# A change to a kernel

A Trainium2 kernel in Tile. Each change is traced through the code before it is run; then its result is given, and at the end why.

## The inputs

From the reference program:

~~~python
D_MODEL = 1024
BATCH = 1
SEQ = 256
DEPTH = 2
N_MIXERS = 4
HEAD_DIM = 64
Q_BLOCK = 128
D_FF = 2816
EPS = 1e-6
NEG = -1e30
FORCE = 1e9
NSA_HQ = 16
NSA_HKV = 4
CMP_BLOCK = 32
CMP_STRIDE = 16
CMP_HIDDEN = 256
SEL_BLOCK = 64
SEL_TOPK = 16
NSA_WINDOW = 512
NSA_IN = NSA_HQ * HEAD_DIM + 6 * NSA_HKV * HEAD_DIM + 3 * NSA_HQ
DIFF_H = 8
DIFF_IN = 3 * DIFF_H * 2 * HEAD_DIM
GDN_H = 8
GDN_DK = 128
GDN_DV = 128
GDN_CONV = 4
GDN_CHUNK = 64
GDN_QKV = GDN_H * (2 * GDN_DK + GDN_DV)
GDN_IN = GDN_QKV + 2 * GDN_H + GDN_H * GDN_DV
SWA_HQ = 16
SWA_HKV = 4
SWA_WINDOW = 128
SWA_IN = (SWA_HQ + 2 * SWA_HKV) * HEAD_DIM
kernel_name = "hybrid_nsa_diff_gdn_swa_macaron"
f32 = jnp.float32
~~~

The reference program's inputs, by name, type and shape:

~~~text
x: float32 [1, 256, 1024]
ffn1_norm: float32 [2, 1024]
ffn1_w_in: float32 [2, 1024, 5632]
ffn1_w_out: float32 [2, 2816, 1024]
mix_norm: float32 [2, 1024]
ffn2_norm: float32 [2, 1024]
ffn2_w_in: float32 [2, 1024, 5632]
ffn2_w_out: float32 [2, 2816, 1024]
nsa_w_in: float32 [1, 1024, 2608]
nsa_w_out: float32 [1, 1024, 1024]
nsa_q_norm: float32 [1, 64]
nsa_k_norm: float32 [1, 3, 64]
nsa_cmp_pos: float32 [1, 2, 32, 64]
nsa_cmp_w1: float32 [1, 2, 2048, 256]
nsa_cmp_w2: float32 [1, 2, 256, 64]
diff_w_in: float32 [1, 1024, 3072]
diff_w_out: float32 [1, 1024, 1024]
diff_q_norm: float32 [1, 64]
diff_k_norm: float32 [1, 64]
diff_lambda: float32 [1, 4, 64]
diff_subln: float32 [1, 128]
gdn_w_in: float32 [0, 1024, 4112]
gdn_w_out: float32 [0, 1024, 1024]
gdn_conv_w: float32 [0, 4, 3072]
gdn_a_log: float32 [0, 8]
gdn_dt_bias: float32 [0, 8]
gdn_o_norm: float32 [0, 128]
swa_w_in: float32 [0, 1024, 1536]
swa_w_out: float32 [0, 1024, 1024]
swa_q_norm: float32 [0, 64]
swa_k_norm: float32 [0, 64]
swa_sinks: float32 [0, 16]
~~~

## The kernel

This version passes the check below.

~~~python
import math
from contextlib import ExitStack
import numpy as np
import concourse.bass as bass
import concourse.tile as tile
from concourse import mybir
from concourse._compat import with_exitstack
F32 = mybir.dt.float32
F32R = mybir.dt.float32r
I32 = mybir.dt.int32
AF = mybir.ActivationFunctionType
ALU = mybir.AluOpType
AX = mybir.AxisListType
P = 128
D = 1024
S = 256
KT = D // P
FF = 2816
NPAIR = FF // 256
EPS = 1e-6
DH = 64
HQ = 16
HKV = 4
NCMP = 16
BIG = 1e35
C_ID = 0
C_DP = 128
C_DC = 384
C_SL = 416
C_HM = 432
C_RV = 440
C_W = 442
def _shape_constants():
    c = np.zeros((P, C_W), np.float32)
    c[:, C_ID:C_ID + P] = np.eye(P)
    t = np.arange(P)[:, None]
    s = np.arange(256)[None, :]
    c[:, C_DP:C_DP + 256] = np.where(s <= t + P, t + P - s, BIG)
    c[:, C_SL:C_SL + HQ] = 2.0 ** (-8.0 * np.arange(1, HQ + 1) / HQ)
    n = np.arange(NCMP)[None, :]
    for tb in range(2):
        dist = (tb * P + t) - (16 * n + 31)
        c[:, C_DC + tb * NCMP:C_DC + (tb + 1) * NCMP] = np.where((dist >= 0) & (n < NCMP - 1), dist, BIG)
        c[:, C_RV + tb] = (tb * P + t[:, 0] >= 31)
    for h in range(8):
        c[h * NCMP:(h + 1) * NCMP, C_HM + h] = 1.0
    return c
class Stream:
    def __init__(self, nc, wp, rb, sb):
        self.nc, self.wp, self.chunks = nc, wp, []
        self.rb, self.ahead = rb, sb - 1
        self.raw, self.split = {}, {}
        self.nl = self.ns = self.i = 0
        self.done = 0
        self.eager = True
        self.pool = 0
    def _load(self):
        i = self.nl
        raw = self.wp["raw"].tile([P, 2048], F32, tag="raw", name=f"raw{i}")
        self.chunks[i][2](raw)
        self.raw[i] = raw
        self.nl += 1
    def _piece(self, step):
        i = self.ns
        _, w, _, split = self.chunks[i]
        raw = self.raw[i]
        if split:
            if self.done == 0:
                self.split[i] = (self.wp["hi"].tile([P, 2048], F32R, tag="hi", name=f"whi{i}"),
                                 self.wp["lo"].tile([P, 2048], F32R, tag="lo", name=f"wlo{i}"))
            hi, lo = self.split[i]
            a, b = self.done, min(w, self.done + step)
            self.nc.scalar.copy(hi[:, a:b], raw[:, a:b])
            m = b - int((b - a) * self.pool) // 64 * 64
            self.nc.vector.tensor_tensor(lo[:, a:m], raw[:, a:m], hi[:, a:m].bitcast(F32), op=ALU.subtract)
            if m < b:
                self.nc.gpsimd.tensor_tensor(lo[:, m:b], raw[:, m:b], hi[:, m:b].bitcast(F32), op=ALU.subtract)
            self.done = b
        else:
            self.split[i] = (raw, None)
            self.done = w
        if self.done == w:
            self.raw.pop(i)
            self.ns += 1
            self.done = 0
        self.loads()
    def loads(self):
        while self.nl < min(len(self.chunks), self.ns + self.rb):
            self._load()
    def pump(self, n=1, step=2048):
        self.loads()
        while n > 0 and self.ns < min(len(self.chunks), self.i + self.ahead):
            self._piece(step)
            n -= 1
    def next(self, key):
        i = self.i
        assert self.chunks[i][0] == key, (self.chunks[i][0], key)
        while self.ns <= i:
            self._piece(2048)
        self.i += 1
        if self.eager:
            self.pump(99)
        return self.split.pop(i)
@with_exitstack
def trunk_kernel(ctx, tc, x, ffn1_norm, ffn1_w_in, ffn1_w_out, mix_norm, ffn2_norm, ffn2_w_in, ffn2_w_out,
                 nsa_w_in, nsa_w_out, nsa_q_norm, nsa_k_norm, nsa_cmp_pos, nsa_cmp_w1, nsa_cmp_w2,
                 diff_w_in, diff_w_out, diff_q_norm, diff_k_norm, diff_lambda, diff_subln, consts, out):
    nc = tc.nc
    pool = lambda name, bufs, **kw: ctx.enter_context(tc.tile_pool(name=name, bufs=bufs, **kw))
    cp = pool("cp", 1)
    xp = pool("xp", 1)
    wp = {k: pool("w" + k, 3) for k in ("raw", "hi", "lo")}
    wk = pool("wk", 2)
    bp = pool("bp", 1)
    tp = pool("tp", 2)
    pp = pool("pp", 1, space=bass.MemoryType.PSUM)
    B = [pp.tile([P, 512], F32, name=f"bank{i}") for i in range(8)]
    uid = [0]
    def nm(s):
        uid[0] += 1
        return f"{s}_{uid[0]}"
    def t8(name, dt=F32):
        return bp.tile([P, 2048], dt, tag="t8", bufs=5, name=nm(name))
    def t2(name, w=512, dt=F32):
        return wk.tile([P, 512], dt, tag="t2", bufs=8, name=nm(name))[:, :w]
    def t3(name, w=768):
        return wk.tile([P, 768], F32, tag="t3", bufs=4, name=nm(name))[:, :w]
    def tiny(name, w):
        return tp.tile([P, 32], F32, tag="tiny", bufs=24, name=nm(name))[:, :w]
    def halves(ap, n):
        return ap.rearrange("p (a b) -> p a b", a=n)
    x_nat = t8("xnat").rearrange("p (b d) -> p b d", b=2)
    xsrc = x[0].rearrange("(b p) d -> p b d", p=P)
    cst = cp.tile([P, C_W], F32, name="cst")
    rows_a = cp.tile([48, P], F32, name="rows_a")
    rows_b = cp.tile([40, P], F32, name="rows_b")
    gcol = cp.tile([P, 96], F32, name="gcol")
    w2sb = cp.tile([P, 2, 2, DH], F32, name="w2sb")
    lam = cp.tile([P, 256], F32, name="lam")
    gk = cp.tile([P, 4], F32, name="gk")
    gsub = cp.tile([P, 1], F32, name="gsub")
    nlam = cp.tile([P, 1], F32, name="nlam")
    POOLN = nc.vector
    lam_init = 0.8 - 0.6 * math.exp(-0.3)
    ident = cst[:, C_ID:C_ID + P]
    dp = cst[:, C_DP:C_DP + 256]
    distc = cst[:, C_DC:C_DC + 32].rearrange("p (b n) -> p b n", b=2)
    slopes = cst[:, C_SL:C_SL + HQ]
    hmask = cst[:, C_HM:C_HM + 8]
    rowv = cst[:, C_RV:C_RV + 2]
    ones = cp.tile([P, 2], F32, name="ones")
    W = Stream(nc, wp, 3, 3)
    def src_cols(key, w, k0, nk, ranges):
        tot = sum(r[1] for r in ranges)
        def fn(raw):
            v = raw[:, :nk * tot].rearrange("p (k f) -> p k f", k=nk)
            o = 0
            for c0, wd in ranges:
                nc.sync.dma_start(v[:, :, o:o + wd],
                                  w[k0 * P:(k0 + nk) * P, c0:c0 + wd].rearrange("(k p) f -> p k f", p=P))
                o += wd
        W.chunks.append((key, nk * tot, fn, True))
    def src_w1(kv, i0):
        def fn(raw):
            v = raw.rearrange("p (i f) -> p i f", i=8)
            for c in range(2):
                r0 = (16 * c + i0) * DH
                nc.sync.dma_start(v[c * DH:(c + 1) * DH],
                                  nsa_cmp_w1[0, kv, r0:r0 + 8 * DH, :].rearrange("(i d) f -> d i f", d=DH))
        W.chunks.append(("w1", 2048, fn, False))
    def plan_ffn(w_in, w_out):
        for p in range(NPAIR):
            for k0 in (0, 4):
                src_cols("in", w_in, k0, 4, [(256 * p, 256), (FF + 256 * p, 256)])
            if p:
                src_cols("out", w_out, 2 * (p - 1), 2, [(0, D)])
        src_cols("out", w_out, 2 * (NPAIR - 1), 2, [(0, D)])
    def plan_proj(key, w, ranges, split):
        k0 = 0
        for nk in split:
            src_cols(key, w, k0, nk, ranges)
            k0 += nk
    def plan_op(w, order):
        for half, hg in order:
            src_cols("op%d%d" % (half, hg), w, 4 * hg, 4, [(512 * half, 512)])
    def first_chunk(raw):
        v = raw.rearrange("p (k c f) -> p k c f", k=4, c=2)
        for k0 in (0, 2):
            for c in range(2):
                nc.sync.dma_start(v[:, k0:k0 + 2, c, :], ffn1_w_in[0, k0 * P:(k0 + 2) * P, c * FF:c * FF + 256].rearrange("(k p) f -> p k f", p=P))
            if k0 == 0:
                nc.sync.dma_start(x_nat[:, :, 512:], xsrc[:, :, 512:])
    plan_ffn(ffn1_w_in[0], ffn1_w_out[0])
    W.chunks[0] = W.chunks[0][:2] + (first_chunk, True)
    wi = nsa_w_in[0]
    plan_proj("kc", wi, [(1024, 512)], (4, 4))
    plan_proj("k", wi, [(1536, 256), (2048, 256)], (4, 4))
    for kv in range(2):
        src_cols("q0", wi, 4 * kv, 4, [(0, 512)])
        src_w1(kv, 0)
        src_w1(kv, 8)
    plan_proj("v", wi, [(1792, 256), (2304, 304)], (3, 3, 2))
    plan_proj("q1", wi, [(512, 512)], (4, 4))
    plan_op(nsa_w_out[0], ((0, 0), (1, 0), (0, 1), (1, 1)))
    plan_ffn(ffn2_w_in[0], ffn2_w_out[0])
    plan_ffn(ffn1_w_in[1], ffn1_w_out[1])
    for key, c0 in (("dk0", 1024), ("dq0", 0), ("dv0", 2048), ("dk1", 1536), ("dq1", 512), ("dv1", 2560)):
        plan_proj(key, diff_w_in[0], [(c0, 512)], (4, 4))
    plan_op(diff_w_out[0], ((0, 0), (1, 0), (0, 1), (1, 1)))
    plan_ffn(ffn2_w_in[1], ffn2_w_out[1])
    nc.sync.dma_start(cst[:, :P], consts[:, :P])
    nc.sync.dma_start(x_nat[:, :, :512], xsrc[:, :, :512])
    nc.scalar.dma_start(rows_a[0:16, :], ffn1_norm.rearrange("l (k p) -> (l k) p", p=P))
    nc.vector.memset(ones, 1.0)
    xT = xp.tile([P, KT, S], F32, name="xT")
    def setup_late():
        for i, g in enumerate((mix_norm, ffn2_norm)):
            nc.sync.dma_start(rows_a[16 + 16 * i:32 + 16 * i, :], g.rearrange("l (k p) -> (l k) p", p=P))
        nc.sync.dma_start(cst[:, P:], consts[:, P:])
        for c in range(2):
            cs = slice(c * DH, (c + 1) * DH)
            nc.sync.dma_start(rows_b[0:1, cs], nsa_q_norm)
            nc.sync.dma_start(rows_b[1:4, cs], nsa_k_norm[0])
            nc.sync.dma_start(rows_b[4:5, cs], diff_q_norm)
            nc.sync.dma_start(rows_b[5:6, cs], diff_k_norm)
            for kv in range(2):
                nc.sync.dma_start(rows_b[8 + 16 * kv:24 + 16 * kv, cs], nsa_cmp_pos[0, kv, 16 * c:16 * c + 16, :])
        nc.sync.dma_start(rows_b[6:7, :], diff_subln)
        nc.sync.dma_start(rows_b[7:8, :], diff_subln)
        nc.sync.dma_start(w2sb, nsa_cmp_w2[0].rearrange("v (c p) d -> p v c d", p=P))
        nc.sync.dma_start(lam, bass.AP(tensor=diff_lambda.tensor, offset=diff_lambda.offset, ap=[[0, P], [1, 256]]))
    def setup_late2(b):
        nc.tensor.transpose(b[:, :48], rows_a, ident[:48, :48])
        nc.vector.tensor_copy(gcol[:, 16:48], b[:, 16:48])
        nc.tensor.transpose(b[:, 64:104], rows_b, ident[:40, :40])
        nc.vector.tensor_copy(gcol[:, 48:88], b[:, 64:104])
        nc.vector.tensor_scalar(gk[:, :3], gcol[:, 49:52], gcol[:, 48:49], -0.125, op0=ALU.mult, op1=ALU.mult)
        nc.vector.tensor_scalar(gk[:, 3:4], gcol[:, 53:54], gcol[:, 52:53], -0.125, op0=ALU.mult, op1=ALU.mult)
        nc.vector.tensor_scalar(gsub, gcol[:, 54:55], 1.0 - lam_init, None, op0=ALU.mult)
    posT = gcol[:, 56:88].rearrange("p (v i) -> p v i", v=2)
    def make_lambda():
        lpr = t2("lpr", 128)
        for c in range(2):
            nc.vector.tensor_tensor(lpr[:, c * DH:(c + 1) * DH], lam[:, 2 * c * DH:(2 * c + 1) * DH],
                                    lam[:, (2 * c + 1) * DH:(2 * c + 2) * DH], op=ALU.mult)
        lsum = tiny("lsum", 2)
        nc.vector.tensor_reduce(lsum, halves(lpr, 2), axis=AX.X, op=ALU.add)
        lexp = tiny("lexp", 2)
        nc.scalar.activation(lexp, lsum, AF.Exp)
        nc.vector.scalar_tensor_tensor(nlam, lexp[:, 1:2], -lam_init, lexp[:, 0:1], op0=ALU.add, op1=ALU.subtract)
    def rsqrt(h, n, out=None, np_=P, eng=None):
        eng = eng or nc.vector
        y, a = out if out is not None else tiny("ry", n)[:np_], tiny("ra", n)[:np_]
        nc.vector.tensor_scalar(a.bitcast(I32), h.bitcast(I32), 1, None, op0=ALU.logical_shift_right)
        nc.vector.tensor_scalar(y.bitcast(I32), a.bitcast(I32), -1, 0x5F3759DF - 0x00400000 + 0x40000000, op0=ALU.mult, op1=ALU.add)
        for _ in range(3):
            eng.tensor_tensor(a, y, y, op=ALU.mult)
            eng.tensor_tensor(a, a, h, op=ALU.mult)
            eng.scalar_tensor_tensor(y, a, 1.5, y, op0=ALU.add, op1=ALU.mult)
        return y
    class Norm:
        def __init__(self, g0):
            self.g0 = g0
            self.hi = xp.tile([P, KT, S], F32R, tag="xhi", name=nm("xhi"))
            self.lo = xp.tile([P, KT, S], F32R, tag="xlo", name=nm("xlo"))
            self.acc = xp.tile([P, 512], F32, tag="acc", bufs=1, name=nm("acc"))
        def bank(self, b, src=None):
            for k in (2 * b, 2 * b + 1):
                g = gcol[:, self.g0 + k:self.g0 + k + 1]
                nc.scalar.activation(self.hi[:, k, :], xT[:, k, :] if src is None else src[:, k - 2 * b], AF.Copy, scale=g)
                nc.vector.scalar_tensor_tensor(self.lo[:, k, :], xT[:, k, :], g, self.hi[:, k, :].bitcast(F32),
                                               op0=ALU.mult, op1=ALU.subtract)
            xb = xT[:, 2 * b:2 * b + 2, :].rearrange("p k t -> p (k t)")
            sq = self.acc if b == 0 else t2("sq")
            if src is None:
                nc.scalar.activation(sq, xb, AF.Square)
            else:
                nc.gpsimd.tensor_tensor(sq, xb, xb, op=ALU.mult)
            if b:
                nc.gpsimd.tensor_tensor(self.acc, self.acc, sq, op=ALU.add)
        def rms(self, ps):
            for tb in range(2):
                for c in range(2):
                    nc.tensor.matmul(ps[:, 2 * tb:2 * tb + 2], self.acc[:, c * S + tb * P:c * S + (tb + 1) * P], ones,
                                     start=(tb == 0 and c == 0), stop=c == 1, skip_group_check=True)
            v = tiny("v", 2)
            nc.vector.tensor_scalar(v, halves(ps[:, 0:4], 2)[:, :, 0], -0.5 / D, -0.5 * EPS, op0=ALU.mult, op1=ALU.add)
            self.r = xp.tile([P, 2], F32, tag="rcol", bufs=2, name=nm("rcol"))
            rsqrt(v, 2, self.r)
        def bcast(self, pb):
            for tb in range(2):
                nc.tensor.matmul(pb[:, tb * P:(tb + 1) * P], self.r[:, tb:tb + 1].to_broadcast([P, P]), ident,
                                 start=tb == 0, stop=True, skip_group_check=True)
            self.rb = xp.tile([P, S], F32, tag="rb", bufs=1, name=nm("rb"))
            nc.vector.tensor_copy(self.rb, pb[:, :S])
    def mm3(ps, wh, wl, xh, xl, start, stop):
        nc.tensor.matmul(ps, wh, xh, start=start, stop=False, skip_group_check=True)
        nc.tensor.matmul(ps, wh, xl, start=False, stop=False, skip_group_check=True)
        nc.tensor.matmul(ps, wl, xh, start=False, stop=stop, skip_group_check=True)
    def residual_bank(b, scale, nxt):
        xb = xT[:, 2 * b:2 * b + 2, :].rearrange("p k t -> p (k t)")
        nc.vector.scalar_tensor_tensor(xb, B[b], scale, xb, op0=ALU.mult, op1=ALU.add)
        nxt.bank(b)
    def ffn(nrm, nxt_g, last=False, first=False):
        hbuf = {}
        xn = None
        def stage1(p):
            gs = [B[4 + 2 * (p % 2)], B[5 + 2 * (p % 2)]]
            for half in range(2):
                hi, lo = W.next("in")
                hv = hi.rearrange("p (k c f) -> p k c f", k=4, c=2)
                lv = lo.rearrange("p (k c f) -> p k c f", k=4, c=2)
                for kk in range(4):
                    k = half * 4 + kk
                    for j in range(2):
                        for c in range(2):
                            mm3(gs[j][:, c * S:(c + 1) * S], hv[:, kk, c, j * P:(j + 1) * P], lv[:, kk, c, j * P:(j + 1) * P],
                                nrm.hi[:, k, :], nrm.lo[:, k, :], k == 0 and c == 0, k == KT - 1)
                    if p == 0 and k == 6:
                        nrm.rms(B[0])
                    if p == 1 and k == 1:
                        nrm.bcast(B[1])
                        evac(0)
        def evac(p):
            gs = [B[4 + 2 * (p % 2)], B[5 + 2 * (p % 2)]]
            hh = halves(t2("hh", 512, F32R), 2)
            hl = halves(t2("hl", 512, F32R), 2)
            ab = [t2("ab"), t2("ab")]
            sh = [t2("sh"), t2("sh")]
            for j in range(2):
                nc.vector.tensor_tensor(halves(ab[j], 2), halves(gs[j], 2), nrm.rb[:, None, :].to_broadcast([P, 2, S]), op=ALU.mult)
            for j in range(2):
                nc.scalar.activation(sh[j][:, :S], ab[j][:, :S], AF.Silu)
            for j in range(2):
                nc.vector.tensor_tensor(sh[j][:, S:], sh[j][:, :S], ab[j][:, S:], op=ALU.mult)
            for j in range(2):
                nc.scalar.copy(hh[:, j, :], sh[j][:, S:])
            for j in range(2):
                nc.vector.tensor_tensor(hl[:, j, :], sh[j][:, S:], hh[:, j, :].bitcast(F32), op=ALU.subtract)
            hbuf[p] = (hh, hl)
        def stage2(p, nxt=None):
            hh, hl = hbuf.pop(p)
            hi, lo = W.next("out")
            hv = hi.rearrange("p (j d) -> p j d", j=2)
            lv = lo.rearrange("p (j d) -> p j d", j=2)
            end = p == NPAIR - 1
            if last:
                for tb in range(2):
                    for ch in range(2):
                        yb = B[2 * tb + ch]
                        for j in range(2):
                            mm3(yb, hh[:, j, tb * P:(tb + 1) * P], hl[:, j, tb * P:(tb + 1) * P],
                                hv[:, j, ch * 512:(ch + 1) * 512], lv[:, j, ch * 512:(ch + 1) * 512],
                                p == 0 and j == 0, end and j == 1)
                        if end:
                            yo = t2("yo")
                            nc.vector.scalar_tensor_tensor(yo, yb, 0.5, xn[:, tb, ch * 512:(ch + 1) * 512],
                                                           op0=ALU.mult, op1=ALU.add)
                            nc.sync.dma_start(out[0, tb * P:(tb + 1) * P, ch * 512:(ch + 1) * 512], yo)
                return
            for d in range(KT):
                for j in range(2):
                    mm3(B[d // 2][:, (d % 2) * S:(d % 2 + 1) * S], hv[:, j, d * P:(d + 1) * P], lv[:, j, d * P:(d + 1) * P],
                        hh[:, j, :], hl[:, j, :], p == 0 and j == 0 and d % 2 == 0, end and j == 1)
                if end and d % 2:
                    residual_bank(d // 2, 0.5, nxt)
        for p in range(NPAIR):
            stage1(p)
            if p:
                evac(p)
            if p == NPAIR - 1 and first:
                setup_late2(B[4 + 2 * ((p + 1) % 2)])
            if p == 0 and last:
                xn = t8("xn").rearrange("p (b d) -> p b d", b=2)
                for tb in range(2):
                    for ch in range(2):
                        pt = B[2 + ch]
                        for kk in range(4):
                            nc.tensor.transpose(pt[:, kk * P:(kk + 1) * P], xT[:, ch * 4 + kk, tb * P:(tb + 1) * P], ident)
                        nc.scalar.copy(xn[:, tb, ch * 512:(ch + 1) * 512], pt)
            if p == 2 and first:
                setup_late()
            if p:
                stage2(p - 1)
        if last:
            stage2(NPAIR - 1)
            return None
        nxt = Norm(nxt_g)
        stage2(NPAIR - 1, nxt)
        return nxt
    def proj(key, nrm, segs, split):
        tot = sum(sg[1] for sg in segs[0])
        k = 0
        for nk in split:
            hi, lo = W.next(key)
            hv = hi[:, :nk * tot].rearrange("p (k f) -> p k f", k=nk)
            lv = lo[:, :nk * tot].rearrange("p (k f) -> p k f", k=nk)
            for kk in range(nk):
                for tb in range(2):
                    o = 0
                    for ps, w, opens in segs[tb]:
                        mm3(ps, nrm.hi[:, k, tb * P:(tb + 1) * P], nrm.lo[:, k, tb * P:(tb + 1) * P],
                            hv[:, kk, o:o + w], lv[:, kk, o:o + w], k == 0 and opens, k == KT - 1)
                        o += w
                yield k
                k += 1
    def full(b):
        return [[(B[b], 512, True)], [(B[b + 1], 512, True)]]
    def qk_norm(b, nrm, r2, outs):
        ss = tiny("ss", 16)
        for tb in range(2):
            sq = t2("qsq")
            nc.scalar.activation(sq, B[b + tb], AF.Square)
            nc.vector.tensor_reduce(ss[:, tb * 8:(tb + 1) * 8], halves(sq, 8), axis=AX.X, op=ALU.add)
        v = tiny("qv", 16)
        for tb in range(2):
            nc.vector.tensor_scalar(v[:, tb * 8:(tb + 1) * 8], ss[:, tb * 8:(tb + 1) * 8], r2[:, tb:tb + 1], -0.5 * EPS,
                                    op0=ALU.mult, op1=ALU.add)
        y = rsqrt(v, 16, eng=POOLN)
        for tb in range(2):
            nc.vector.tensor_scalar(y[:, tb * 8:(tb + 1) * 8], y[:, tb * 8:(tb + 1) * 8], nrm.r[:, tb:tb + 1], None, op0=ALU.mult)
            nc.vector.tensor_tensor(halves(outs[tb], 8), halves(B[b + tb], 8),
                                    y[:, tb * 8:(tb + 1) * 8].unsqueeze(2).to_broadcast([P, 8, DH]), op=ALU.mult)
    def r2_of(nrm):
        r2 = xp.tile([P, 2], F32, tag="r2", bufs=2, name=nm("r2"))
        nc.vector.tensor_tensor(r2, nrm.r, nrm.r, op=ALU.mult)
        nc.vector.tensor_scalar(r2, r2, -0.5 / DH, None, op0=ALU.mult)
        return r2
    def bias_tile(slope):
        b = wk.tile([P, 256], F32, tag="bias", bufs=3, name=nm("bias"))
        nc.gpsimd.tensor_scalar(b, dp, slope, None, op0=ALU.mult)
        return b
    def score_exp(ps, bias, p, mn, sm):
        nc.vector.tensor_tensor_reduce(p, ps, bias, 1.0, 3e38, op0=ALU.add, op1=ALU.min, accum_out=mn)
        nc.scalar.activation(p, p, AF.Exp, bias=mn, scale=-1.0, accum_out=sm)
    def out_proj(half, hg, oh, ol, nxt, scale):
        hi, lo = W.next("op%d%d" % (half, hg))
        hv, lv = halves(hi, 4), halves(lo, 4)
        for jp in range(2):
            for dd in range(4):
                d = half * 4 + dd
                for j in (2 * jp, 2 * jp + 1):
                    mm3(B[d // 2][:, (d % 2) * S:(d % 2 + 1) * S], hv[:, j, dd * P:(dd + 1) * P], lv[:, j, dd * P:(dd + 1) * P],
                        oh[:, 4 * hg + j, :], ol[:, 4 * hg + j, :], hg == 0 and j == 0 and d % 2 == 0, hg == 1 and j == 3)
                if hg == 1 and jp == 1 and d % 2:
                    residual_bank(d // 2, scale, nxt)
                if dd % 2:
                    yield
    def run(gen):
        for _ in gen:
            pass
    class Fill:
        def __init__(self, gen):
            self.gen, self.live = gen, True
        def __call__(self, n=1):
            while self.live and n > 0:
                try:
                    next(self.gen)
                except StopIteration:
                    self.live = False
                n -= 1
    def head_loop(n, qk, chain, tr, pv, fill, counts, mid=None):
        qk(0)
        chain(0)
        if mid:
            mid(0)
        for i in range(n):
            with tc.high_priority(offset=0):
                tr(i)
                if i + 1 < n:
                    qk(i + 1)
                    chain(i + 1)
            W.pump(1, 1024)
            fill(counts[i])
            W.pump(1, 1024)
            with tc.high_priority(offset=0):
                if mid and i + 1 < n:
                    mid(i + 1)
                pv(i)
    NSA_FILL = [2, 2, 2, 2, 2, 2, 2, 1, 2, 2, 2, 2, 2, 2, 1, 1]
    def nsa(nrm, nxt_g):
        for k in proj("kc", nrm, full(4), (4, 4)):
            if k == 5:
                nrm.rms(B[0])
        r = nrm.r
        r2 = r2_of(nrm)
        kcn = t8("kcn").rearrange("p (b h c d) -> p b h c d", b=2, h=8, c=2)
        for tb in range(2):
            nc.scalar.activation(kcn[:, tb], halves(B[4 + tb], 8).unsqueeze(2).to_broadcast([P, 8, 2, DH]), AF.Copy,
                                 scale=r[:, tb:tb + 1])
        kc2 = [bp.tile([P, 16, 65], F32, tag="kc2", bufs=2, name=nm("kc2")) for _ in range(2)]
        for kv in range(2):
            nc.gpsimd.tensor_copy(kc2[kv][:, :, 64], posT[:, kv, :])
            nc.gpsimd.memset(kc2[kv][DH:, :, :64].rearrange("p l (h n) -> p l h n", h=HKV)[:, :, :, 15], 0.0)
        def kc_t(kv, tb):
            pt = B[2 + tb]
            for h in range(HKV):
                nc.tensor.transpose(pt[:, h * P:(h + 1) * P], kcn[:, tb, kv * HKV + h].rearrange("p c d -> p (c d)"), ident)
            dst = kc2[kv][:, :, :64].rearrange("p l (h n) -> p h n l", h=HKV)
            src = pt.rearrange("p (h n l) -> p h n l", h=HKV, l=16)
            nc.scalar.copy(dst[:DH, :, tb * 8:tb * 8 + 8], src[:DH])
            if tb:
                nc.vector.tensor_copy(dst[DH:, :, 7:15], src[DH:])
            else:
                nc.vector.tensor_copy(dst[DH:, :, 0:7], src[DH:, :, 1:8])
        for k in proj("k", nrm, full(6), (4, 4)):
            if k >= 4:
                kc_t((k - 4) // 2, k % 2)
        kn = [t2("kn"), t2("kn")]
        qk_norm(6, nrm, r2, kn)
        kd = t8("kd").rearrange("p (b h c d) -> p b h c d", b=2, h=8, c=2)
        for tb in range(2):
            nc.scalar.copy(kd[:, tb], halves(kn[tb], 8).unsqueeze(2).to_broadcast([P, 8, 2, DH]))
        kTh = t8("kTh", F32R).rearrange("p (h c s) -> p h c s", h=HKV, c=2)
        kTl = t8("kTl", F32R).rearrange("p (h c s) -> p h c s", h=HKV, c=2)
        def k_t(br, tb):
            pt = B[2 + tb]
            for h in range(HKV):
                nc.tensor.transpose(pt[:, h * P:(h + 1) * P], kd[:, tb, br * HKV + h].rearrange("p c d -> p (c d)"), ident)
            dst = kTh[:, :, br, tb * P:(tb + 1) * P]
            nc.scalar.activation(dst, halves(pt, HKV), AF.Copy, scale=gk[:, 1 + br:2 + br])
            nc.vector.scalar_tensor_tensor(kTl[:, :, br, tb * P:(tb + 1) * P], halves(pt, HKV), gk[:, 1 + br:2 + br],
                                           dst.bitcast(F32), op0=ALU.mult, op1=ALU.subtract)
        kcT = bp.tile([P, HKV, 2, NCMP], F32R, tag="kcT", name=nm("kcT"))
        vb = []
        def mlp():
            for kv in range(2):
                for half in range(2):
                    raw, _ = W.next("w1")
                    wv = halves(raw, 8)
                    for c in range(2):
                        for ii in range(8):
                            i = half * 8 + ii
                            nc.tensor.matmul(B[4][:, (kv * 2 + c) * 65:(kv * 2 + c + 1) * 65], wv[:, ii, c * P:(c + 1) * P],
                                             kc2[kv][:, i, :],
                                             start=(kv == 0 and i == 0 and c == 0), stop=i == 15, skip_group_check=True)
                        yield
            hx, hg = t2("hx", 256), t2("hg", 256)
            hb = tiny("hb", 4)
            h65 = B[4][:, :260].rearrange("p (c n) -> p c n", n=65)
            nc.scalar.copy(hb, h65[:, :, 64])
            nc.vector.tensor_tensor(halves(hx, 4), h65[:, :, :64], hb.unsqueeze(2).to_broadcast([P, 4, 64]), op=ALU.add)
            nc.vector.tensor_tensor(hg, hx, hx, op=ALU.mult)
            c0 = math.sqrt(2.0 / math.pi)
            nc.vector.tensor_scalar(hg, hg, c0 * 0.044715, c0, op0=ALU.mult, op1=ALU.add)
            nc.vector.tensor_tensor(hg, hg, hx, op=ALU.mult)
            nc.scalar.activation(hg, hg, AF.Tanh)
            nc.vector.tensor_scalar(hg, hg, 1.0, 0.5, op0=ALU.add, op1=ALU.mult)
            nc.vector.tensor_tensor(hx, hx, hg, op=ALU.mult)
            yield
            pc = B[4][:, 320:448]
            for kv in range(2):
                for c in range(2):
                    nc.tensor.matmul(pc[:DH, kv * DH:(kv + 1) * DH], hx[:, (kv * 2 + c) * DH:(kv * 2 + c + 1) * DH],
                                     w2sb[:, kv, c, :], start=c == 0, stop=c == 1, skip_group_check=True)
            cc, ck = t2("cc", 192), t2("ck", 128)
            nc.vector.tensor_copy(cc[:DH, :P], pc[:DH])
            css = tiny("css", 1)[:DH]
            nc.scalar.activation(cc[:DH, P:], cc[:DH, :DH], AF.Square, accum_out=css)
            cv = tiny("cv", 1)[:DH]
            nc.vector.tensor_scalar(cv, css, -0.5 / DH, -0.5 * EPS, op0=ALU.mult, op1=ALU.add)
            cr = rsqrt(cv, 1, np_=DH, eng=POOLN)
            for c in range(2):
                nc.vector.tensor_scalar(ck[:DH, c * DH:(c + 1) * DH], cc[:DH, :DH], cr[:, 0:1], None, op0=ALU.mult)
            yield
            rr = t2("rr", 256)
            for g in range(2):
                for a in range(2):
                    c0 = (2 * g + a) * NCMP
                    nc.gpsimd.tensor_copy(halves(rr[:DH, g * P + a * DH:g * P + (a + 1) * DH], 4),
                                          ident[:DH, c0:c0 + NCMP].unsqueeze(1).to_broadcast([DH, 4, NCMP]))
            pk = B[5]
            nc.tensor.transpose(pk[:, :DH], ck[:DH], ident[:DH, :DH])
            for g in range(2):
                nc.tensor.matmul(pk[:, (1 + g) * DH:(2 + g) * DH], rr[:DH, g * P:(g + 1) * P], cc[:DH, DH:P],
                                 start=True, stop=True, skip_group_check=True)
            kv_ = halves(pk[:, :DH], HKV)
            nc.scalar.activation(kcT[:, :, 0, :], kv_, AF.Copy, scale=gk[:, 0:1])
            nc.vector.scalar_tensor_tensor(kcT[:, :, 1, :], kv_, gk[:, 0:1], kcT[:, :, 0, :].bitcast(F32),
                                           op0=ALU.mult, op1=ALU.subtract)
            vt_ = bp.tile([P, 2, 8, DH], F32, tag="kc2", bufs=2, name=nm("vb"))
            vb.extend(vt_[:, g] for g in range(2))
            for g in range(2):
                nc.vector.tensor_tensor(vb[g], pk[:, (1 + g) * DH:(2 + g) * DH].unsqueeze(1).to_broadcast([P, 8, DH]),
                                        hmask.unsqueeze(2).to_broadcast([P, 8, DH]), op=ALU.mult)
            yield
        m = mlp()
        for k in proj("q0", nrm, full(0), (4, 4)):
            next(m)
            if k >= 4:
                k_t((k - 4) // 2, k % 2)
        def q_norm(b, dst):
            qn = [t2("qn"), t2("qn")]
            qk_norm(b, nrm, r2, qn)
            qhl = dst.rearrange("p (b h c d) -> p b h c d", b=2, h=8, c=2)
            for tb in range(2):
                t = qhl[:, tb]
                nc.scalar.copy(t[:, :, 0, :], halves(qn[tb], 8))
                nc.vector.tensor_tensor(t[:, :, 1, :], halves(qn[tb], 8), t[:, :, 0, :].bitcast(F32), op=ALU.subtract)
            return qhl
        qT = bp.tile([P, HQ, S], F32R, tag="qT", bufs=1, name=nm("qT"))
        def q_t(qhl, g, tb, hh, pt):
            for h in range(4):
                nc.tensor.transpose(pt[:, h * P:(h + 1) * P],
                                    qhl[:, tb, hh * 4 + h].rearrange("p c d -> p (c d)").bitcast(F32), ident)
            h0 = g * 8 + hh * 4
            (nc.scalar.copy if hh else nc.vector.tensor_copy)(qT[:, h0:h0 + 4, tb * P:(tb + 1) * P], halves(pt, 4))
        qhl0 = q_norm(0, t8("qhl", F32R))
        vsegs = [[(B[2][:, 0:256], 256, True), (B[3][:, 0:304], 304, True)],
                 [(B[2][:, 256:512], 256, False), (B[7][:, 0:304], 304, True)]]
        for k in proj("v", nrm, vsegs, (3, 3, 2)):
            if k in (0, 2, 4):
                next(m)
            if k >= 4:
                j = k - 4
                q_t(qhl0, 0, j % 2, j // 2, B[(6, 0, 1, 6)[j]])
        vn = bp.tile([P, 2, 512], F32, tag="vn", name=nm("vn"))
        gate = bp.tile([P, 2, 48], F32, tag="gate", name=nm("gate"))
        nr = tiny("nr", 2)
        nc.vector.tensor_scalar(nr, r, -1.0, None, op0=ALU.mult)
        for tb in range(2):
            nc.scalar.activation(gate[:, tb, :], B[3 + 4 * tb][:, 256:304], AF.Exp, scale=nr[:, tb:tb + 1])
        for tb in range(2):
            nc.scalar.activation(vn[:, tb, 0:256], B[2][:, tb * 256:(tb + 1) * 256], AF.Copy, scale=r[:, tb:tb + 1])
            nc.scalar.activation(vn[:, tb, 256:512], B[3 + 4 * tb][:, 0:256], AF.Copy, scale=r[:, tb:tb + 1])
        gv = gate.rearrange("p b (h c) -> p b h c", c=3)
        fcg = bp.tile([P, 2, HQ], F32, tag="fcg", name=nm("fcg"))
        o = t8("o").rearrange("p (b f) -> p b f", b=2)
        oh = t8("oh", F32R).rearrange("p (k t) -> p k t", k=KT)
        ol = t8("ol", F32R).rearrange("p (k t) -> p k t", k=KT)
        oc_ = []
        def gates():
            nc.vector.tensor_scalar(gate, gate, 1.0, None, op0=ALU.add)
            nc.vector.reciprocal(gate, gate)
            for tb in range(2):
                nc.vector.tensor_scalar(fcg[:, tb, :], gv[:, tb, :, 0], rowv[:, tb:tb + 1], None, op0=ALU.mult)
        def cmp_group(g):
            pes, fs = [], []
            hs = slice(8 * g, 8 * g + 8)
            for tb in range(2):
                for h in range(8):
                    nc.tensor.matmul(B[tb][:, h * 32:(h + 1) * 32], qT[:, 8 * g + h, tb * P:(tb + 1) * P],
                                     kcT[:, 2 * g + h // 4].rearrange("p c n -> p (c n)"), start=True, stop=True, skip_group_check=True)
            yield
            for tb in range(2):
                pv_ = B[tb][:, :256].rearrange("p (h c n) -> p h c n", h=8, c=2)
                sc = t2("csc", 128)
                sv = halves(sc, 8)
                nc.gpsimd.tensor_tensor(sv, distc[:, tb, None, :].to_broadcast([P, 8, NCMP]),
                                        slopes[:, hs].unsqueeze(2).to_broadcast([P, 8, NCMP]), op=ALU.mult)
                nc.vector.tensor_tensor(sv, pv_[:, :, 0, :], sv, op=ALU.add)
                nc.vector.tensor_tensor(sv, pv_[:, :, 1, :], sv, op=ALU.add)
                mn = tiny("cmn", 8)
                nc.vector.tensor_reduce(mn, sv, axis=AX.X, op=ALU.min)
                nc.vector.tensor_tensor(sv, mn.unsqueeze(2).to_broadcast([P, 8, NCMP]), sv, op=ALU.subtract)
                pe = t2("cpe", 128)
                nc.scalar.activation(pe, sc, AF.Exp)
                sm = tiny("csm", 8)
                nc.vector.tensor_reduce(sm, halves(pe, 8), axis=AX.X, op=ALU.add)
                f = tiny("cf", 8)
                nc.vector.reciprocal(f, sm)
                nc.vector.tensor_tensor(f, f, fcg[:, tb, hs], op=ALU.mult)
                pes.append(pe)
                fs.append(f)
                yield
            for tb in range(2):
                nc.tensor.transpose(B[tb][:, 256:384], pes[tb], ident)
                pcT = t2("pcT", 128)
                nc.scalar.copy(pcT, B[tb][:, 256:384])
                pes[tb] = pcT
            yield
            for tb in range(2):
                nc.tensor.matmul(B[tb], pes[tb], vb[g].rearrange("p h d -> p (h d)"), start=True, stop=True)
                nc.vector.tensor_tensor(halves(oc_[0][:, tb, g * 512:(g + 1) * 512], 8), halves(B[tb], 8),
                                        fs[tb].unsqueeze(2).to_broadcast([P, 8, DH]), op=ALU.mult)
                yield
        def o_add(hp):
            cs = slice(hp * P, (hp + 1) * P)
            nc.gpsimd.tensor_tensor(o[:, :, cs], o[:, :, cs], oc_[0][:, :, cs], op=ALU.add)
        def o_pair(hp, pt):
            cs = slice(hp * P, (hp + 1) * P)
            for tb in range(2):
                nc.tensor.transpose(pt[:, tb * P:(tb + 1) * P], o[:, tb, cs], ident)
            nc.scalar.copy(oh[:, hp, :], pt[:, :S])
            nc.vector.tensor_tensor(ol[:, hp, :], pt[:, :S], oh[:, hp, :].bitcast(F32), op=ALU.subtract)
        def filler():
            gates()
            for _ in proj("q1", nrm, full(0), (4, 4)):
                yield
            oc_.append(xp.tile([P, 2048], F32, tag="xhi", name=nm("oc")).rearrange("p (b f) -> p b f", b=2))
            qhl1 = q_norm(0, xp.tile([P, 2048], F32R, tag="xlo", name=nm("qhl")))
            for n, _ in enumerate(cmp_group(0)):
                yield
                if n >= 3:
                    for j in ((n - 3) * 2, (n - 3) * 2 + 1):
                        if j < 4:
                            q_t(qhl1, 1, j % 2, j // 2, B[2 + j % 2])
            for n, _ in enumerate(cmp_group(1)):
                yield
                if n == 3:
                    for hp in range(4):
                        o_add(hp)
            for hp in range(4):
                o_pair(hp, B[2])
                yield
            yield from out_proj(0, 0, oh, ol, None, 1.0)
        st = {}
        biases = [bias_tile(2.0 ** (-(i + 1) / 2.0)) for i in range(2)]
        def qk(i):
            kvh = i // 4
            for n, kk in enumerate((kTh, kTl)):
                nc.tensor.matmul(halves(B[4][:, :256], 2), qT[:, i, 0:P], kk[:, kvh, :, 0:P], start=n == 0, stop=n == 1)
            for n, kk in enumerate((kTh, kTl)):
                nc.tensor.matmul(halves(B[5], 2), qT[:, i, P:S], kk[:, kvh], start=n == 0, stop=n == 1)
            st[i] = dict(bias=biases.pop(0))
            if i + 2 < HQ:
                biases.append(bias_tile(2.0 ** (-(i + 3) / 2.0)))
        def chain(i):
            d = st[i]
            p = d["p"] = t3("p")
            mn, sm = tiny("mn", 4), tiny("sm", 4)
            d["sm"] = sm
            for br in range(2):
                sl = slice(br * P, (br + 1) * P)
                score_exp(B[4][:, sl], d["bias"][:, P:], p[:, sl], mn[:, br:br + 1], sm[:, br:br + 1])
            for br in range(2):
                sl = slice(256 + br * 256, 512 + br * 256)
                score_exp(B[5][:, br * 256:(br + 1) * 256], d["bias"], p[:, sl], mn[:, 2 + br:3 + br], sm[:, 2 + br:3 + br])
        def tr(i):
            p = st[i]["p"]
            a, b = B[6], B[(7, 3)[i % 2]]
            for c in range(4):
                nc.tensor.transpose(a[:, c * P:(c + 1) * P], p[:, 256 + c * P:256 + (c + 1) * P], ident)
            for c in range(2):
                nc.tensor.transpose(b[:, c * P:(c + 1) * P], p[:, c * P:(c + 1) * P], ident)
            pT = st[i]["pT"] = t3("pT")
            nc.scalar.copy(pT[:, 256:], a)
            nc.vector.tensor_copy(pT[:, :256], b[:, :256])
        def pv(i):
            d = st.pop(i)
            pT, sm = d["pT"], d["sm"]
            kvh = i // 4
            b = B[(7, 3)[i % 2]][:, 256:]
            for br in range(2):
                v0 = br * 256 + kvh * DH
                nc.tensor.matmul(b[:, br * DH:(br + 1) * DH], pT[:, br * P:(br + 1) * P], vn[:, 0, v0:v0 + DH], start=True, stop=True,
                                 skip_group_check=True)
                for sb in range(2):
                    c = 256 + br * 256 + sb * P
                    nc.tensor.matmul(b[:, P + br * DH:P + (br + 1) * DH], pT[:, c:c + P], vn[:, sb, v0:v0 + DH],
                                     start=sb == 0, stop=sb == 1, skip_group_check=True)
            f = tiny("f", 4)
            nc.vector.reciprocal(f, sm)
            nc.vector.tensor_tensor(halves(f, 2), halves(f, 2), gv[:, :, i, 1:3], op=ALU.mult)
            tmp = t2("ot", 256)
            nc.vector.tensor_tensor(halves(tmp, 4), halves(b, 4), f.unsqueeze(2).to_broadcast([P, 4, DH]), op=ALU.mult)
            tv = tmp.rearrange("p (b c d) -> p b c d", b=2, c=2)
            nc.gpsimd.tensor_tensor(o[:, :, i * DH:(i + 1) * DH], tv[:, :, 0], tv[:, :, 1], op=ALU.add)
        fill = Fill(filler())
        W.eager = False
        W.pool = 0.5
        head_loop(HQ, qk, chain, tr, pv, fill, NSA_FILL)
        W.eager = True
        W.pool = 0.25
        fill(1000)
        for hp in range(4, 8):
            o_add(hp)
            o_pair(hp, B[4 + hp % 4])
        run(out_proj(1, 0, oh, ol, None, 1.0))
        nxt = Norm(nxt_g)
        run(out_proj(0, 1, oh, ol, nxt, 1.0))
        run(out_proj(1, 1, oh, ol, nxt, 1.0))
        return nxt
    def diff(nrm, nxt_g):
        vt = t8("v").rearrange("p (b f) -> p b f", b=2)
        kT = t8("kT").rearrange("p (h t) -> p h t", h=8)
        qT = t8("qT").rearrange("p (h t) -> p h t", h=8)
        oh = t8("oh", F32R).rearrange("p (k t) -> p k t", k=KT)
        ol = t8("ol", F32R).rearrange("p (k t) -> p k t", k=KT)
        def k_t(n, g, tb, pt):
            for c in range(4):
                nc.tensor.transpose(pt[:, c * P:(c + 1) * P], n[tb][:, c * P:(c + 1) * P], ident)
            nc.scalar.activation(kT[:, g * 4:g * 4 + 4, tb * P:(tb + 1) * P], halves(pt, 4), AF.Copy, scale=gk[:, 3:4])
        def q_t(n, g, tb, pt):
            for c in range(4):
                nc.tensor.transpose(pt[:, c * P:(c + 1) * P], n[tb][:, c * P:(c + 1) * P], ident)
            nc.scalar.copy(qT[:, g * 4:g * 4 + 4, tb * P:(tb + 1) * P], halves(pt, 4))
        def v_ev(g, b):
            for tb in range(2):
                nc.scalar.activation(vt[:, tb, g * 512:(g + 1) * 512], B[b + tb], AF.Copy, scale=nrm.r[:, tb:tb + 1])
        def normed(b, name):
            n = [t2(name), t2(name)]
            qk_norm(b, nrm, r2, n)
            return n
        for k in proj("dk0", nrm, full(4), (4, 4)):
            if k == 5:
                nrm.rms(B[0])
            if k == 6:
                make_lambda()
        r2 = r2_of(nrm)
        kn = normed(4, "kn")
        for k in proj("dq0", nrm, full(6), (4, 4)):
            if k >= 6:
                k_t(kn, 0, k - 6, B[2 + k - 6])
        qn = normed(6, "qn")
        for tb in range(2):
            q_t(qn, 0, tb, B[4 + tb])
        ob = {}
        def sub_a(j):
            b = B[7]
            raw = ob[j] = t2("oraw")
            nc.vector.tensor_copy(raw, b)
        def sub_b(j, pt):
            raw = ob.pop(j)
            sq = t2("dsq")
            nc.scalar.activation(sq, raw, AF.Square)
            ss = tiny("dss", 4)
            nc.vector.tensor_reduce(ss, halves(sq, 4), axis=AX.X, op=ALU.add)
            v = tiny("dv", 4)
            nc.vector.tensor_scalar(v, ss, -0.5 / P, -0.5 * EPS, op0=ALU.mult, op1=ALU.add)
            y = rsqrt(v, 4, eng=POOLN)
            on = t2("on")
            nc.vector.tensor_tensor(halves(on, 4), halves(raw, 4), y.unsqueeze(2).to_broadcast([P, 4, P]), op=ALU.mult)
            yield
            for c in range(4):
                nc.tensor.transpose(pt[:, c * P:(c + 1) * P], on[:, c * P:(c + 1) * P], ident)
            dst = oh[:, 2 * j:2 * j + 2, :].rearrange("p h t -> p (h t)")
            nc.scalar.activation(dst, pt, AF.Copy, scale=gsub[:, 0:1])
            nc.vector.scalar_tensor_tensor(ol[:, 2 * j:2 * j + 2, :].rearrange("p h t -> p (h t)"), pt, gsub[:, 0:1],
                                           dst.bitcast(F32), op0=ALU.mult, op1=ALU.subtract)
            yield
        def filler():
            for k in proj("dv0", nrm, full(0), (4, 4)):
                yield
            v_ev(0, 0)
            for _ in proj("dk1", nrm, full(2), (4, 4)):
                yield
            kn = normed(2, "kn")
            for k in proj("dq1", nrm, full(0), (4, 4)):
                if k >= 6:
                    k_t(kn, 1, k - 6, B[2 + k - 6])
                yield
            qn = normed(0, "qn")
            for k in proj("dv1", nrm, full(2), (4, 4)):
                if k in (2, 3):
                    q_t(qn, 1, k - 2, B[k - 2])
                yield
            v_ev(1, 2)
            for j in range(2):
                yield from sub_b(j, B[2 + j])
            yield from out_proj(0, 0, oh, ol, None, 1.0)
            yield from sub_b(2, B[2])
            yield from out_proj(1, 0, oh, ol, None, 1.0)
        st = {}
        biases = [bias_tile(2.0 ** (-(h + 1))) for h in range(2)]
        def qk(h):
            bias = biases.pop(0)
            if h + 2 < 8:
                biases.append(bias_tile(2.0 ** (-(h + 3))))
            for c in range(2):
                pr = slice(c * DH, (c + 1) * DH)
                nc.tensor.matmul(B[4 + c][:, :P], qT[pr, h, 0:P], kT[pr, h, 0:P], start=True, stop=True, skip_group_check=True)
                nc.tensor.matmul(B[4 + c][:, P:P + S], qT[pr, h, P:S], kT[pr, h, :], start=True, stop=True, skip_group_check=True)
            st[h] = dict(bias=bias)
        def chain(h):
            d = st[h]
            p = d["p"] = t3("p")
            mn, sm = tiny("mn", 4), tiny("sm", 4)
            d["sm"] = sm
            for c in range(2):
                sl = slice(c * P, (c + 1) * P)
                score_exp(B[4 + c][:, :P], d["bias"][:, P:], p[:, sl], mn[:, c:c + 1], sm[:, c:c + 1])
                sl = slice(256 + c * 256, 512 + c * 256)
                score_exp(B[4 + c][:, P:P + S], d["bias"], p[:, sl], mn[:, 2 + c:3 + c], sm[:, 2 + c:3 + c])
        def mid(h):
            d = st[h]
            p = d["p"]
            f = tiny("f", 4)
            nc.vector.reciprocal(f, d["sm"])
            fv = halves(f, 2)
            nc.vector.tensor_scalar(fv[:, :, 1], fv[:, :, 1], nlam[:, 0:1], None, op0=ALU.mult)
            for tb in range(2):
                o0, w = (0, P) if tb == 0 else (256, S)
                nc.vector.tensor_scalar(p[:, o0 + w:o0 + 2 * w], p[:, o0 + w:o0 + 2 * w], f[:, 2 * tb + 1:2 * tb + 2], None,
                                        op0=ALU.mult)
                nc.vector.scalar_tensor_tensor(p[:, o0:o0 + w], p[:, o0:o0 + w], f[:, 2 * tb:2 * tb + 1],
                                               p[:, o0 + w:o0 + 2 * w], op0=ALU.mult, op1=ALU.add)
        def tr(h):
            p = st[h]["p"]
            for i, c in enumerate((0, 256, 256 + P)):
                nc.tensor.transpose(B[6][:, i * P:(i + 1) * P], p[:, c:c + P], ident)
            aT = st[h]["aT"] = t2("aT", 384)
            nc.scalar.copy(aT, B[6][:, :384])
        def pv(h):
            aT = st.pop(h)["aT"]
            vs = slice(h * P, (h + 1) * P)
            a = (h % 2) * 256
            nc.tensor.matmul(B[7][:, a:a + P], aT[:, :P], vt[:, 0, vs], start=True, stop=True, skip_group_check=True)
            for sb in range(2):
                nc.tensor.matmul(B[7][:, a + P:a + 2 * P], aT[:, (1 + sb) * P:(2 + sb) * P], vt[:, sb, vs],
                                 start=sb == 0, stop=sb == 1, skip_group_check=True)
            if h % 2:
                sub_a(h // 2)
        fill = Fill(filler())
        W.eager = False
        W.pool = 0.5
        head_loop(8, qk, chain, tr, pv, fill, [9,8,11,5,2,3,3,1], mid)
        W.eager = True
        W.pool = 0.25
        s3 = sub_b(3, B[4])
        next(s3)
        fill(1000)
        run(s3)
        nxt = Norm(nxt_g)
        run(out_proj(0, 1, oh, ol, nxt, 1.0))
        run(out_proj(1, 1, oh, ol, nxt, 1.0))
        return nxt
    W.loads()
    nc.tensor.transpose(B[4][:, :16], rows_a[:16, :], ident[:16, :16])
    nc.vector.tensor_copy(gcol[:, :16], B[4][:, :16])
    nrm = Norm(0)
    for b in range(4):
        for kk in range(2):
            for tb in range(2):
                nc.tensor.transpose(B[b][:, kk * S + tb * P:kk * S + (tb + 1) * P],
                                    x_nat[:, tb, (2 * b + kk) * P:(2 * b + kk + 1) * P], ident)
        nc.vector.tensor_copy(xT[:, 2 * b:2 * b + 2, :].rearrange("p k t -> p (k t)"), B[b])
        nrm.bank(b, halves(B[b], 2))
        if b < 2:
            W.pump(2, 512)
    W.pump(99, 512)
    nrm = ffn(nrm, 16, first=True)
    W.pool = 0.25
    nrm = nsa(nrm, 32)
    W.pool = 0
    nrm = ffn(nrm, 8)
    nrm = ffn(nrm, 24)
    W.pool = 0.25
    nrm = diff(nrm, 40)
    W.pool = 0
    ffn(nrm, None, last=True)
_INS = ["x", "ffn1_norm", "ffn1_w_in", "ffn1_w_out", "mix_norm", "ffn2_norm", "ffn2_w_in", "ffn2_w_out",
        "nsa_w_in", "nsa_w_out", "nsa_q_norm", "nsa_k_norm", "nsa_cmp_pos", "nsa_cmp_w1", "nsa_cmp_w2",
        "diff_w_in", "diff_w_out", "diff_q_norm", "diff_k_norm", "diff_lambda", "diff_subln"]
_OUTS = [((1, S, D), "float32")]
def kernel(**inputs):
    import concourse.bacc as _bacc
    from concourse.bass_utils import run_bass_kernel_spmd as _run
    nc = _bacc.Bacc("TRN2", target_bir_lowering=False, num_devices=1)
    arrays, args = {}, []
    data = {name: np.ascontiguousarray(inputs[name]) for name in _INS}
    data["consts"] = _shape_constants()
    for name, a in data.items():
        arrays[f"in_{name}_dram"] = a
        args.append(nc.dram_tensor(f"in_{name}_dram", a.shape, mybir.dt.from_np(a.dtype), kind="ExternalInput").ap())
    for i, (shape, dtype) in enumerate(_OUTS):
        args.append(nc.dram_tensor(f"out_{i}_dram", shape, mybir.dt.from_np(np.dtype(dtype)), kind="ExternalOutput").ap())
    with tile.TileContext(nc) as tc:
        trunk_kernel(tc, *args)
    r = _run(nc, [arrays], core_ids=[0])
    return r.results[0]["out_0_dram"]
~~~

## The check

Each version is built for the chip and then run in the instruction-level simulator with its race detector on. The run must end, and the outputs must be finite and agree with the reference within bounds. A version can fail by a data race, a semaphore race, a deadlock, NaN or inf, wrong values, a read of memory that it has not written, or a refusal by the build. The simulator fills memory that was never written with NaN and refuses most reads of bytes that still belong to an earlier tile. Tile gives a tile its slot at its first write; tiles of one tag take their slots in the order in which the code first writes them, while other ready work may be reordered; a deadlock over slots is found when the kernel is built.

## Change 1, to the kernel above

~~~diff
--- before.py
+++ after.py
@@ -904,7 +904,7 @@
         fill = Fill(filler())
         W.eager = False
         W.pool = 0.5
-        head_loop(8, qk, chain, tr, pv, fill, [9,8,11,5,2,3,3,1], mid)
+        head_loop(8, qk, chain, tr, pv, fill, [9,8,8,8,2,3,4,2], mid)
         W.eager = True
         W.pool = 0.25
         s3 = sub_b(3, B[4])
~~~

### Trace

1. The diff has one hunk: the `counts` list handed to `head_loop` in `diff` goes from `[9,8,11,5,2,3,3,1]` to `[9,8,8,8,2,3,4,2]`. No shape, bank or tag changes. What moves is the point at which pieces of `filler()` are issued relative to `qk`, `mid` and `pv`. Buffers reached through it: `kT`, `qT`, `vt`, `oh`, `ol`, `ob`, tag `t2`, banks `B[0]` to `B[3]`.

2. Numbering of the filler's yields. `dv0` gives 1 to 8. `v_ev(0, 0)` runs on resumption 9, and `dk1` gives 9 to 16. `normed(2, "kn")` runs on 17, and `dq1` gives 17 to 24, with `k_t(kn, 1, k - 6, ...)` at k=6 and 7, hence 23 and 24. `normed(0, "qn")` runs on 25, and `dv1` gives 25 to 32, with `if k in (2, 3): q_t(qn, 1, k - 2, B[k - 2])` at 27 and 28. `v_ev(1, 2)` runs on 33 with the first half of `sub_b(0)`; `sub_b(0)` takes 33 and 34, `sub_b(1)` 35 and 36. `out_proj(0, 0)` yields twice per `jp`: 37 to 40. `sub_b(2)` is 41 and 42, and `out_proj(1, 0)` is 43 to 46.

3. Cumulative counts after the fill of i = 0..7. Before: 9, 17, 28, 33, 35, 38, 41, 42. After: 9, 17, 25, 33, 35, 38, 42, 44. The main difference is at i=2: 25 rather than 28.

4. Order inside an iteration: `tr(i)`, then `qk(i + 1)` and `chain(i + 1)`, then `fill(counts[i])`, then `mid(i + 1)` and `pv(i)`. So `qk(h)` sees only what was issued up to the fill of iteration h-2. First trips: qk(0) precedes all fills, and qk(1) to qk(3) read heads 1 to 3, written by `q_t(qn, 0, tb, B[4 + tb])` and `k_t(kn, 0, ...)` before the loop. Those reads are covered.

5. Middle trip: is head 4 ready when iteration 3 issues `qk(4)`? It reads `qT[pr, h, 0:P]`, `qT[pr, h, P:S]` and `kT[pr, h, :]` with h=4. Head 4 belongs to g=1. For `kT`, both writes fall at yields 23 and 24, within 25, so that operand is present.

6. For `qT`, the only writer of heads 4 to 7 is `nc.scalar.copy(qT[:, g * 4:g * 4 + 4, tb * P:(tb + 1) * P], halves(pt, 4))` with g=1, at yields 27 and 28. With 25 issued by the end of iteration 2, neither has been written into the program when `qk(4)` is issued. Both come in iteration 3's fill, yields 26 to 33, after `qk(4)` and `chain(4)`.

7. Could scheduling put the copy ahead of the matmul? Dependencies follow traced order, so a read traced before a write becomes a write-after-read edge: the copy waits for the matmul. The matmul therefore reads columns of `qT` that nobody wrote. Column range: head 4 starts at element 4*256 = 1024 of the 2048-wide tile; the earlier g=0 copies filled elements 0 to 1023 only.

8. What lies in those bytes? `qT = t8("qT")` draws from tag `t8` with `bufs=5`, whose slots were used by `xnat` and then by the `nsa` tiles such as `kcn`, `kd`, `o`, `oh` and `ol`. The slot was claimed by the first write to `qT`, and its upper half still holds an earlier tile's data. The read hits it on every schedule.

9. Remaining places. `pv(4)` needs `vt` heads 4 to 7 from `v_ev(1, 2)` at 33, reached in i=3. `sub_b(0)` pops `ob[0]` at 33, after pv(1); `sub_b(1)` pops at 35 in i=4, after pv(3); `sub_b(2)` pops at 41 in i=6, after pv(5). Weight chunk keys keep their order, since the filler is sequential. The two `qn` tiles now span iteration 2 into 3 beside `oraw` and `aT`: about five of the eight `t2` slots, no shortage seen.

10. `out_proj(1, 0)` at 43 and 44 in i=7 writes `B[2]` and `B[3]` after `sub_b(2, B[2])` has read its bank, and reads `oh` rows 0 to 3, complete by 36. Nothing new fails there.

11. Weighing: one certain fault. The two matmuls per half in `qk(4)` should read half of `qT` before its first write, leftover from an earlier `t8` tile, and the simulator should refuse that read before any wrong value can reach `out`. Forecast: failure by reading unwritten or foreign bytes.

Verdict before the run: it reads memory that it has not written, or goes out of bounds (chance of passing: 3 in 100).

### Result

The version read memory that it had not written, or went out of bounds.

~~~text
RuntimeError: Attempt to read data for sbuf tensor qT_437_8082 (id: 808) accessed memory that's potentially conflicting with
  - kTl_101_2464 (line 123, id: 235)
~~~

## Trying a fix

Step 6 found this fault. The message's `qT_437` is the `qT` of `diff`; `kTl_101` is `nsa`'s `kTl`, the earlier `t8` tile that step 8 left open. The two group-1 `q_t` calls must come by resumption 25, keeping the new counts.

~~~diff
--- before.py
+++ after.py
@@ -843,6 +843,7 @@
             qn = normed(0, "qn")
             for k in proj("dv1", nrm, full(2), (4, 4)):
-                if k in (2, 3):
-                    q_t(qn, 1, k - 2, B[k - 2])
+                if k == 0:
+                    for tb in range(2):
+                        q_t(qn, 1, tb, B[tb])
                 yield
             v_ev(1, 2)
~~~

Resumption 25 now traces `normed(0, "qn")` and both copies into heads 4 to 7, so `qk(4)` follows them. `B[0]` and `B[1]` are overwritten only after `qk_norm` has read them, and `dv1` accumulates in `B[2]` and `B[3]`. The remaining risk is the tail: `out_proj(1, 0)` starts in iteration 7, but its weight key, three weight slots and `oh` rows 0 to 3 fit. Passing is very likely. Chance of passing: 93 in 100.

The patched version passed the check.

The pass confirms that both group-1 copies, now traced by resumption 25, precede `qk(4)` and that all eight new counts run. It cures the fault; the patched version was not run on a chip. Given up is the spacing: both `q_t` calls follow `dv1`'s first step instead of its third and fourth. The margin is zero: the first three counts total exactly the 25 that `qk(4)` needs. In `nsa`, `NSA_FILL`'s first seven counts total 14, one more than `qk(8)` needs, since both copies that write head 8 are traced on resumption 13.

## Why change 1 failed

The rule, from the code and the traced order: the counts of iterations 0 to h-2 must cover the last write of every head that `qk(h)` reads. For h=4 the first three counts had to sum to at least 28 while `q_t` stood at yields 27 and 28. The original `9,8,11` gave exactly 28, which protected these lines.

On a chip the values would be wrong too: a later copy cannot feed an earlier matmul, so the scores of head 4 would be computed from stale bytes in place of its queries. Not run.

The trace in hindsight. The steps that decided it are 3, 5 and 6, on the total of 25 and on yields 23, 24, 27 and 28; all recount correctly, as do the yield numbers up to 46. Step 11's "half of `qT`" is loose, since `qk(4)` reads only head 4, 256 of the 1024 unwritten elements. Step 8's sample list leaves out the tile that turned out to own the bytes.

Steps 9 and 10 stand: the patched version keeps the totals 9, 17, 25, 33, 35, 38, 42, 44 and ran to the end with them. That bears out the order of the `ob` pops and of the weight keys, and the early start of `out_proj(1, 0)`. Step 9's "about five of the eight `t2` slots" is an estimate; the pass shows no deadlock over slots but does not test the figure.

To carry over. When filler counts in an interleaved loop are rebalanced, number the generator's yields and check that the cumulative count before each reader, here each head's `qk`, covers the last write of what it reads, remembering that `qk(i + 1)` comes before the fill of iteration i.
